# A change to a kernel

A Trainium2 kernel in Tile. Each change is traced through the code before it is run; then its result is given, and at the end why.

## The inputs

From the reference program:

~~~python
D_MODEL = 2048
BATCH = 1
SEQ = 512
DEPTH = 2
N_MIXERS = 2
N_ATTN_LAYERS = (DEPTH + 1) // 2
N_RWKV_LAYERS = DEPTH // 2
N_VRES_LAYERS = max(N_RWKV_LAYERS - 1, 0)
DA_HEAD_DIM = 128
DA_VALUE_DIM = 2 * DA_HEAD_DIM
DA_HEADS = D_MODEL // DA_VALUE_DIM
DA_WIDTH = DA_HEADS * DA_VALUE_DIM
DA_IN_COLS = 4 * DA_WIDTH
ROPE_THETA = 10000.0
Q_BLOCK = 128
RW_HEAD_DIM = 64
RW_HEADS = D_MODEL // RW_HEAD_DIM
RW_WIDTH = RW_HEADS * RW_HEAD_DIM
DECAY_RANK = max(32, int(round(1.8 * D_MODEL ** 0.5 / 32)) * 32)
ICLR_RANK = max(32, int(round(1.8 * D_MODEL ** 0.5 / 32)) * 32)
VRES_RANK = max(32, int(round(1.3 * D_MODEL ** 0.5 / 32)) * 32)
RW_IN_COLS = 4 * RW_WIDTH + DECAY_RANK + ICLR_RANK
RW_SPLITS = [RW_WIDTH, 2 * RW_WIDTH, 3 * RW_WIDTH, 4 * RW_WIDTH, 4 * RW_WIDTH + DECAY_RANK]
GN_EPS = 64e-5
NORM_EPS = 1e-6
kernel_name = "hybrid_diffattn_rwkv7_interleaved"
F32 = jnp.float32
~~~

The reference program's inputs, by name, type and shape:

~~~text
x: float32 [1, 512, 2048]
positions: int32 [1, 512]
norm_w: float32 [2, 2048]
da_w_in: float32 [1, 2048, 8192]
da_q_gain: float32 [1, 128]
da_k_gain: float32 [1, 128]
da_lam_q1: float32 [1, 128]
da_lam_k1: float32 [1, 128]
da_lam_q2: float32 [1, 128]
da_lam_k2: float32 [1, 128]
da_subln_w: float32 [1, 256]
da_w_out: float32 [1, 2048, 2048]
rw_w_in: float32 [1, 2048, 8384]
rw_mu: float32 [1, 8384]
rw_w0: float32 [1, 2048]
rw_decay_up: float32 [1, 96, 2048]
rw_a0: float32 [1, 2048]
rw_iclr_up: float32 [1, 96, 2048]
rw_k_k: float32 [1, 2048]
rw_k_a: float32 [1, 2048]
rw_r_k: float32 [1, 32, 64]
rw_gn_w: float32 [1, 2048]
rw_gn_b: float32 [1, 2048]
rw_w_out: float32 [1, 2048, 2048]
rw_vres_down: float32 [0, 2048, 64]
rw_vres_mu: float32 [0, 64]
rw_v0: float32 [0, 2048]
rw_vres_up: float32 [0, 64, 2048]
~~~

## The kernel

This version passes the check below. Parts that the changes do not touch are left out, as marked.

~~~python
import math
from contextlib import ExitStack
import numpy as np
import concourse.bacc as _bacc
import concourse.bass as bass
import concourse.tile as tile
from concourse import mybir
from concourse._compat import with_exitstack
from concourse.bass_utils import run_bass_kernel_spmd
from concourse.masks import make_identity
F32 = mybir.dt.float32
F32R = mybir.dt.float32r
# ... lines 13 to 19 left out
P = 128
D = 2048
T = 512
KT = D // P
NT = T // P
NH = 8
# ... lines 26 to 30 left out
AHEAD, SCAN, SOLVE = 2000, 5000, 4000
# ... lines 32 to 51 left out
def load_w(g, raw, block, k0, ks, queue=None):
    with g.tc.issue_after(g.last) if g.last and not queue else ExitStack():
        ld = (queue or g.nc.sync).dma_start(out=raw[:, ks, :], in_=block[:, k0 + ks.start : k0 + ks.stop, :])
    g.last = ld.ins if g.last and not queue else g.last
# ... lines 56 to 62 left out
def split_w(g, block, kg, cols, k0, raw=None):
    nc = g.nc
    held = raw is not None and block is not None
    if raw is None:
        raw = g.wraw.tile([P, kg, cols], F32, name="wraw", tag="wraw")
        load_w(g, raw, block, k0, slice(0, kg))
    n = kg // 2
    his, los = [], []
    for k in range(0, kg, n):
        hi = g.wh.tile([P, n, cols], F32R, name="wh", tag="wh")
        lo = g.wl.tile([P, n, cols], F32R, name="wl", tag="wl")
        with ExitStack() as after:
            if held and k0 + k < 4:
                for ins in g.made[k0 + k - 1] if k0 + k else [g.made_prm]:
                    after.enter_context(g.tc.issue_after(ins))
            nc.scalar.copy(hi[:], raw[:, k : k + n])
            g.split = nc.vector.tensor_sub(lo[:], raw[:, k : k + n], hi[:].bitcast(F32)).ins
        his.append(hi)
        los.append(lo)
    return Halves(his, n), Halves(los, n)
# ... lines 83 to 88 left out
class Chain:
    def __init__(self, g, steps, delay=0, at=0, rank=SCAN):
        self.steps, self.wait, self.at, self.rank = steps, delay, at, rank
        g.chains.append(self)
    def step(self, g):
        with g.tc.high_priority(offset=self.rank):
# ... lines 95 to 99 left out
        if self.wait is None:
            g.chains.remove(self)
    def finish(self, g):
        while self.wait is not None:
            with g.tc.issue_after(g.m.ins):
                self.step(g)
class Solve:
# ... lines 107 to 110 left out
    def step(self, g, m=None):
        g.at = m
        with g.tc.high_priority(offset=SOLVE):
            self.wait = next(self.steps, None)
        if self.wait is None:
            g.solve = None
    def finish(self, g):
        while self.wait is not None:
            self.step(g)
# ... lines 120 to 132 left out
def unit_tok(g, aH, aL, block, cols, npp=NT, more=None, late=True):
# ... lines 134 to 136 left out
    KG = 1024 // cols
    m = None
    for k0 in range(0, KT, KG):
        raw, fine = g.first.pop(0) if g.first else (None, False)
# ... lines 141 to 157 left out
    for r0, n, ap in pieces:
# ... lines 159 to 163 left out
    ps = g.ps.tile([P, 512], F32, name="prp", tag="pa", bufs=2)
# ... lines 165 to 198 left out
    for i, nm in enumerate(("da_q_gain", "da_k_gain")):
# ... lines 200 to 258 left out
        with g.tc.high_priority(offset=AHEAD):
# ... lines 260 to 294 left out
def attention(g, h, qkT, qkL, sq, vg, gap, rows=None, yT=None):
    nc, w = g.nc, g.work
    V, VL, G = vg.V, vg.VL, vg.G
    blocks = [Ctx() for _ in range(NT)]
    def scores(t):
        b, N = blocks[t], (t + 1) * P
# ... lines 301 to 304 left out
        for c in range(2):
# ... lines 306 to 314 left out
            nc.scalar.activation(p_[:, :N], s[:, :N], AF.Exp, bias=nb[:, c : c + 1],
                                 scale=sq[:, t, c : c + 1], accum_out=sm[:, c : c + 1])
# ... lines 317 to 323 left out
    def turn(t):
        b, N = blocks[t], (t + 1) * P
# ... lines 326 to 328 left out
        b.at = w.tile([P, 512], F32R, name="at", tag="at", bufs=1)
# ... lines 330 to 378 left out
    g.rowsplit = b.ins
    return hh, hl
class Feed:
    def __init__(self, g, src, n, home, ring=8, first=(6, 4)):
        self.g, self.src, self.n, self.home, self.ring, self.raw, self.rows = g, src, n, home, ring, [], []
        self.load(first[0])
        self.split(first[1])
    def load(self, upto):
        for k in range(len(self.raw), min(upto, self.n)):
            self.raw.append(self.home(k))
            self.g.nc.sync.dma_start(out=self.raw[k], in_=self.src[k * P : (k + 1) * P, :])
# ... lines 390 to 402 left out
        self.pairs, self.i = pairs, i
    def __getitem__(self, k):
        return self.pairs[k][self.i]
KP = 8
GROUPS = ((0, 2), (2, 2), (4, 2), (6, 2))
LOW = {"BKT": 2, "VS": 2, "AR": 3, "BK": 1, "LT": 1, "SX": 3}
QH, VH = 0, 1
class Seven:
# ... lines 411 to 427 left out
        with self.g.tc.high_priority(offset=0):
            self.form_sums(i)
    def form_sums(self, i):
        g, k0 = self.g, GROUPS[i][0]
# ... lines 432 to 450 left out
    def fetch(self, raw, k0, half, h, add=False):
        n = raw.shape[1]
        src = self.win[h, half, :, k0 : k0 + n, :]
        with self.ahead:
            if add:
                self.g.nc.gpsimd.dma_start(out=raw, in_=src, accum_op=ALU.add)
            else:
                self.g.nc.sync.dma_start(out=raw, in_=src)
    @property
    def ahead(self):
        return self.g.tc.high_priority(offset=AHEAD)
    def raw(self, n, k0, half, h):
        with self.ahead:
            raw = self.g.wraw.tile([P, n, 512], F32, name="wraw", tag="wraw")[:]
        self.fetch(raw, k0, half, h)
        return [raw]
# ... lines 467 to 469 left out
    def split(self, raws):
        g, out = self.g, []
        with self.ahead:
            for raw in raws:
                for k in range(raw.shape[1]):
                    hi = g.wh.tile([P, 512], F32R, name="wh", tag="wh")
                    lo = g.wl.tile([P, 512], F32R, name="wl", tag="wl")
                    g.nc.scalar.copy(hi[:], raw[:, k])
                    g.nc.vector.tensor_sub(lo[:], raw[:, k], hi[:].bitcast(F32))
                    out.append((hi, lo))
# ... lines 480 to 484 left out
    def product(self, out, lhs, raw, then=None, first=True, end=True):
        for k, n in GROUPS:
            raws = raw(k, n)
            for i, w in enumerate(self.split(raws)):
                for t in range(2):
                    mm3(self.g.nc, out[t][:], *lhs(k + i, t), w[0][:], w[1][:], first and k + i == 0,
                        end and k + i == KP - 1, self.g, True)
            if then:
                then(k, n, raws)
    def copy(self, out, ps):
        with self.g.tc.high_priority(offset=SCAN):
            for o, x in zip(out, ps):
                self.g.nc.scalar.copy(o[:], x[:])
    def take(self, out, x, y, op=ALU.add):
        with self.g.tc.high_priority(offset=SCAN):
            for o, a, b in zip(out, x, y):
                self.g.nc.vector.tensor_tensor(out=o[:], in0=a[:], in1=b[:], op=op)
    def queries(self, q, last):
# ... lines 503 to 506 left out
        with self.g.tc.high_priority(offset=SCAN):
            norm_qk(self.g, q)
        self.turning = Chain(self.g, keys(self.g, q, qkT, 9), 1, self.g.ticks + (42 if last else 34))
        return qkT
    def first_rows(self):
        g = self.g
        pairs = [g.low.tile([P, 2, T], F32, name="yr", tag=t, bufs=LOW[t]) for t in ("LT", "SX", "SX", "SX")]
        g.feed = Feed(g, g.yd, KT - 2, lambda k: pairs[k // 2][:, k % 2] if k < KP else g.spare(k), 6, (KP, 0))
    def head(self, h):
        g, A, B, U, W, T = self.g, self.A, self.B, self.U, self.W, self.T
        q, q01, q23, held = QK(g, 0), [], [], []
        def tile_of(k, n):
            return [T[:, k : k + n]]
        def grow(k0, half):
            def then(k, n, raws):
                self.fetch(T[:, k : k + n], k0 + k, half, h, True)
            return then
        def renew(k, n, raws):
            if h + 1 < NH:
                self.fetch(T[:, k : k + n], KP + k, QH, h + 1)
        def keep(k, n):
            if k + n < KP:
                held.append(self.raw(n, k, VH, h))
            else:
                q23.extend(q.more(2))
                held.append([x[:, None, :] for x in q23])
                for i, x in enumerate(held[-1]):
                    self.fetch(x, k + i, VH, h)
            return held[-1]
        def widen(k, n, raws):
            for i, x in enumerate(raws):
# ... lines 538 to 540 left out
        P3 = self.rows(KP, 0), lambda k, n: self.raw(n, KP + k, VH, h)
        P4 = self.form("S2"), tile_of, grow(KP, VH)
        P5 = self.rows(KP, 1), tile_of, renew
        P6 = self.form("S1"), lambda k, n: held[k // 2]
        P7 = self.form("S4"), tile_of, grow(0, QH)
        sub = ALU.subtract
        if h == 1:
# ... lines 548 to 550 left out
            self.copy(U, A)
            self.product(A, *P1)
            q01.extend(q.more(2))
            self.copy(q01, B)
            self.take(q01, q01, U, sub)
            self.product(B, *P4)
            self.copy(W, A)
            self.take(W, W, U)
            self.product(A, *P6)
            self.take(q01, q01, B, sub)
            self.take(W, W, B)
            A, B = B, A
        else:
            self.product(B, *P7)
            self.product(A, *P2, end=False)
            q01.extend(q.more(2))
            self.copy(q01, B)
            self.product(B, *P1)
            self.copy(U, A)
            if h == NH - 1:
                self.first_rows()
                P4 = P4[0], P4[1], lambda k, n, raws: [grow(KP, VH)(k, n, raws), g.feed.split(k + n)]
            self.product(A, *P4, first=False)
            self.copy(W, B)
            self.product(B, *P6)
            self.take(q01, q01, A, sub)
            self.take(W, W, A)
        self.product(A, *P5)
        self.take(q01, q01, B)
        self.take(q23, B, W, sub)
# ... lines 581 to 583 left out
        self.take(W, W, A)
        for c in [c for c in g.chains if c is not self.turning]:
            c.finish(g)
        vg = VG(g)
        self.take(U, U, B)
        with g.tc.high_priority(offset=AHEAD if h == NH - 1 else 0):
            for t, x in ((2, W[0]), (3, W[1]), (0, U[0]), (1, U[1])):
                vg.convert(g, t, x)
        self.A, self.B = B, A
        return qkT + (q.sq, vg)
NS = 6
KG = 2
FIRST = {0: 8, 1: 0}
PLAIN = (6, 14)
# ... lines 598 to 609 stand in the diff
        for i, homes in enumerate(self.homes):
# ... lines 611 to 617 stand in the diff
                pool, t, m = tags[0]
                both = pool.tile([P, 2, n, 256], F32R, name="f" + nm, tag=t, bufs=m)
                at = [both[:, 0], both[:, 1]]
            else:
                at = [x[0].tile([P, n, 256], F32R, name="f" + nm, tag=x[1], bufs=x[2])[:] if type(x) is tuple else x
                      for x in tags]
            out = []
            for x in range(KG // n):
                hi, lo, v = at[2 * x], at[2 * x + 1], o[:, x * n : (x + 1) * n]
                nc.scalar.copy(hi, v)
                nc.vector.tensor_sub(lo, v, hi.bitcast(F32))
                out += [(hi[:, k], lo[:, k]) for k in range(n)]
            self.at[nm][i] = out
def add_w(g, raw, w, k0, c):
    g.nc.gpsimd.dma_start(out=raw, in_=w[c // 512, :, k0 : k0 + KG, :], accum_op=ALU.add)
class Blocks:
    def __init__(self, g, w, load, rows, sums, c0, x, acc, Ts, banks, done):
        self.g, self.w, self.load, self.rows, self.sums, self.banks, self.done = g, w, load, rows, sums, banks, done
        self.c1, self.c2, self.x, self.acc, self.Ts = c0, c0 + 512, x, acc, Ts
    def products(self, out, lhs, wt, first, end):
        for k in range(KG):
            for t in range(2):
                aH, aL = lhs(k, t)
                mm3(self.g.nc, out[t][:], aH, aL, wt[0][:, k, :], wt[1][:, k, :], first and k == 0,
                    end and k == KG - 1, self.g, True)
    def block(self, k0, t0):
        return lambda k, t: [x[:, t0 + t * P : t0 + (t + 1) * P] for x in self.rows[k0 + k]]
    def prod(self, out, i, form, raw, first=False, end=False):
        wt = split_w(self.g, None, KG, 512, 0, raw)
        if form in PLACES:
            t, kb = PLACES[form]
            lhs = self.block(FIRST[kb] + i * KG, t * 256)
        else:
            lhs = lambda k, t: [x[:, t * P : (t + 1) * P] for x in self.sums.at[form][i][k]]
        self.products(out, lhs, wt, first, end)
    def plain(self, k0, c, *outs):
# ... lines 654 to 667 stand in the diff
                self.g.nc.vector.tensor_tensor(out=a, in0=a, in1=b[:], op=op)
    def first11(self, i):
        if not i:
            self.X = self.banks(0)
        load_w(self.g, self.Ts[i], self.w[self.c1 // 512], FIRST[0] + i * KG, slice(0, KG))
        self.prod(self.X, i, "11", self.Ts[i], i == 0, i == NS // KG - 1)
        add_w(self.g, self.Ts[i], self.w, FIRST[0] + i * KG, self.c2)
        if i == NS // KG - 1:
            self.take("11", self.X)
    def first12(self, i, bank):
        if not i:
            self.y = self.banks(bank)
        if i < NS // KG:
# ... lines 681 to 719 stand in the diff
        self.done("22")
        self.take("21", X)
        z = self.banks(2)
        for i in range(N):
            if i == last and begin:
                begin(g.m)
# ... lines 726 to 742 stand in the diff
        one.first11(i)
# ... lines 744 to 750 stand in the diff
        two.first11(i)
    two.rest(begin)
def loader(g, w, homes):
    homes = list(homes)
    def load(k0, c):
        homes.append(homes.pop(0))
        pool, tag, bufs = homes[-1]
        raw = pool.tile([P, KG, 512], F32, name="wraw", tag=tag, bufs=bufs)
        load_w(g, raw, w[c // 512], k0, slice(0, KG))
        return raw
    return load
def flat(t):
    n = "abc"[: len(t.shape) - 1]
    n = " ".join(n)
    return t[:].rearrange(f"p {n} -> p ({n})").rearrange("p (k c) -> p k c", k=KG)
def layer0(g, aps):
    nc, tc = g.nc, g.tc
    lx = ExitStack()
    g.lc = lx.enter_context(tc.tile_pool(name="lc0", bufs=1))
    with ExitStack() as cx:
        tmpc = cx.enter_context(tc.tile_pool(name="tmpc", bufs=1))
# ... lines 772 to 775 left out
        def load_x(xt, cs, at):
            with tc.issue_after(g.last) if g.last else ExitStack():
                g.last = nc.sync.dma_start(
                    out=xt[:, :, at], in_=aps["x"][0, :, cs].rearrange("(t p) c -> p t c", p=P)).ins
        def load_first(k0, ks, queue=None):
            return load_w(g, g.first[k0 // 2][0], aps["da_w_in"][0, 0], k0, ks, queue)
        warm = g.ps.tile([P, 512], F32, name="warm", tag="pa", bufs=2)
        def warm_up(n, m=None):
            for _ in range(n):
                with tc.issue_after(m) if m else ExitStack():
                    m = nc.tensor.matmul(warm[:, :P], g.ident[:], g.ident[:], start=True, stop=True).ins
            return m
        with tc.high_priority(offset=AHEAD):
            xs += [xp.tile([P, NT, 512], F32, name=f"x{cb}") for cb in range(4)]
            g.first += [(g.wraw.tile([P, 2, 512], F32, name="wraw", tag="wraw"), i == 0) for i in range(3)]
# ... lines 791 to 795 left out
            on = g.const.tile([P, 1], F32, name="on")
            nc.vector.memset(on[:], 0.0)
            g.on = on
            with tc.issue_after(first):
                nc.scalar.copy(on[:], on[:])
# ... lines 801 to 809 left out
        g.last = None
        g.hH, g.hL, g.made = [], [], []
        def more(n, m):
            for k in range(len(g.hH), min(n, KT)):
                ps = g.ps.tile([P, 512], F32, name="xT", tag="pa", bufs=2)
                cb, c0 = k // 4, k % 4 * P
                for t in range(NT):
                    with tc.issue_after(m.ins if m else warmed):
                        last = nc.tensor.transpose(ps[:, t * P : (t + 1) * P], xs[cb][:, t, c0 : c0 + P], g.ident[:])
                if k == 0:
                    warm_up(7, last.ins)
                with tc.high_priority(offset=AHEAD):
                    g.made.append(make_h(g, ps, k))
        qk0 = unit_tok(g, g.hH, g.hL, aps["da_w_in"][0, 0], 512, more=more)
        sc = g.tmpc.tile([P, NT, 4], F32, name="ssc")
        for cb in range(4):
            for t in range(NT):
                junk = xp.tile([P, 512], F32, name="junkx", tag="junkx")
                with tc.issue_after(g.made[min(4 * cb + 4 + t, KT - 1)][0]):
                    nc.scalar.activation(junk[:], xs[cb][:, t, :], AF.Square, accum_out=sc[:, t, cb : cb + 1])
        nc.vector.reduce_sum(ss[:], sc[:], AX.X)
        nc.vector.tensor_scalar(ss[:], ss[:], 1.0 / D, EPS, ALU.mult, ALU.add)
# ... lines 832 to 835 left out
        with tc.issue_after(g.made[9][0]), tc.issue_after(g.made[9][1]):
# ... lines 837 to 840 left out
        with tc.issue_after(g.made[9][1]):
# ... lines 842 to 846 left out
    with ExitStack() as cx:
        g.work = cx.enter_context(tc.tile_pool(name="work", bufs=2))
# ... lines 849 to 853 left out
        for c in list(g.chains):
            c.finish(g)
        out = VG(g)
        with tc.high_priority(offset=AHEAD):
            for t in range(NT):
                out.convert(g, t, vg[t])
        before = qkT + (q.sq, out)
# ... lines 861 to 867 left out
        Tt = g.work.tile([P, KP, 512], F32, name="Tt", tag="T", bufs=1)
        g.spare = lambda k: Tt[:, (0, 1, 2, 3, 6, 7)[k % 6]]
        feed, rows = g.feed, g.feed.rows
        ch = Chain(g, attention(g, NH - 1, *before, 20, rows, Tt[:, 4:6]), 8)
        g.ssx = g.const.tile([P, NT, 4], F32, name="ssx")
        g.hH, g.hL, xs = [], [], []
        def new_x(cb):
# ... lines 875 to 877 left out
            elif cb == 2:
                xq = Tokens([w.tile([P, 512], F32, name="xq", tag="t1", bufs=4) for _ in range(NT)])
            else:
                both = [w.tile([P, 2, 512], F32, name="xq", tag=t, bufs=1) for t in ("VL", "V")]
                xq = Tokens([x[:, i] for x in both for i in range(2)])
            xs.append(xq)
        def store_x(cb, t):
            xr = xs[cb][:, t, :]
            junk = g.ps.tile([P, 512], F32, name="junkx", tag="pb")
            with tc.high_priority(offset=SCAN):
                nc.scalar.activation(junk[:], xr, AF.Square, accum_out=g.ssx[:, t, cb : cb + 1])
            nc.scalar.dma_start(out=g.xd[t * P : (t + 1) * P, cb * 512 : cb * 512 + 512], in_=xr)
        one = lambda *tags: [(g.const if t[:2] == "dd" else g.low if t in LOW else g.work, t, LOW.get(t, 1))
                             for t in tags]
        homes = ({"S1": one("dd0H", "dd0L"), "S2": one("BKT"), "S4": one("BKT"), "S3": one("VS")},
                 {"S1": one("VS"), "S2": one("AR"), "S4": one("AR"), "S3": one("G")},
                 {"S1": one("BK"), "S2": one("LT"), "S4": one("dd1H", "dd1L"), "S3": one("p0", "p1")})
# ... lines 895 to 901 stand in the diff
            def done(nm):
                for i in range(2):
                    store_x(c0 + PLACES[nm][1], 2 * PLACES[nm][0] + i)
            return done
        def banks(i):
            if i < 2:
                return [g.pp.tile([P, 512], F32, name="pp", tag="pp") for _ in range(2)]
            return [g.ps.tile([P, 512], F32, name="z", tag="pa", bufs=2) for _ in range(2)]
        load = loader(g, aps["da_w_out"], ((g.wraw, "wraw", 3),))
        rs = g.work.tile([P, NT], F32, name="rs1", tag="al", bufs=1)
        ss = g.work.tile([P, NT], F32, name="ss1", tag="yT", bufs=1)
        def scale(cb, t):
            nc.vector.tensor_scalar(xs[cb][:, t, :], xs[cb][:, t, :], rs[:, t : t + 1], None, ALU.mult)
        def normalise(half):
            with tc.high_priority(offset=SOLVE):
                nc.vector.reduce_sum(ss[:, half], g.ssx[:, half], AX.X)
                nc.vector.tensor_scalar(ss[:, half], ss[:, half], 1.0 / D, EPS, ALU.mult, ALU.add)
                rsqrt(g, rs[:, half], ss[:, half], 2, "r4")
                if half.start == 0:
                    for t in range(2):
                        scale(0, t)
        def more_h(n, m):
            for k in range(len(g.hH), min(n, KT)):
                xq, c0 = xs[k // 4], k % 4 * P
                ps = g.ps.tile([P, 512], F32, name="xT", tag="pa", bufs=2)
                for t in range(NT):
                    if c0 == 0 and t >= 2:
                        scale(k // 4, t)
                    with tc.issue_after(m.ins) if m else ExitStack():
                        nc.tensor.transpose(ps[:, t * P : (t + 1) * P], xq[:, t, c0 : c0 + P], g.ident[:])
                with tc.high_priority(offset=AHEAD):
                    make_h(g, ps, KT + k)
        def half_h(k, half, m, bank=(g.ps, "pa", 2)):
            ps = bank[0].tile([P, 512], F32, name="xT", tag=bank[1], bufs=bank[2])
            for i in range(2):
                xq, c0 = xs[(k + i) // 4], (k + i) % 4 * P
                for t in range(2):
                    tt, at = 2 * half + t, (2 * i + t) * P
                    if c0 == 0 and half:
                        scale((k + i) // 4, tt)
                    with tc.issue_after(m.ins) if m else ExitStack():
                        nc.tensor.transpose(ps[:, at : at + P], xq[:, tt, c0 : c0 + P], g.ident[:])
            for i in range(2):
                with tc.high_priority(offset=AHEAD):
                    make_h(g, ps[:, 256 * i : 256 * i + 256], KT + k + i, k + i, half)
        def begin(m):
            normalise(slice(0, 2))
            for k in (0, 2):
                half_h(k, 0, m, (g.pp, "pp", 4))
            for cb in range(1, 4):
                for t in range(2):
                    scale(cb, t)
# ... lines 954 to 960 stand in the diff
        def products(k, wt, s, m):
            for c in range(2):
                wh, wl = [x[:, k % 4, c * RK : (c + 1) * RK] for x in wt]
                m = mm3(nc, pts[c][:RK, s], wh, wl, g.hH[k][:, s], g.hL[k][:, s],
                        k == 0 and s.start == 0, k == KT - 1, g, True)
            return m
        m, wts = g.m, []
        turns = [(k, half) for half in range(2) for k in range(0, KT // 2, 2)]
        for i, (k, half) in enumerate(turns):
            if 0 < i < len(turns) - 1:
# ... lines 971 to 973 left out
            if half == 0 and k % 4 == 0:
                wts.append(split_w(g, lora, 4, 2 * RK, k))
            for kk in (k, k + 1):
                m = products(kk, wts[kk // 4], slice(256 * half, 256 * half + 256), m)
        for k in range(KT // 2, KT):
            if k % 4 == 0:
                wts.append(split_w(g, lora, 4, 2 * RK, k))
# ... lines 981 to 983 left out
        for i in range(2):
# ... lines 985 to 987 left out
            g.dwda.append(split_act(g, m[:RK, :], g.const, f"dd{i}"))
    lx.close()
def make_h(g, ps, col, k=None, half=None):
    nc = g.nc
    if not half:
        g.hH.append(g.hp.tile([P, T], F32R, name="hH", tag="hH"))
        g.hL.append(g.hp.tile([P, T], F32R, name="hL", tag="hL"))
    s = slice(0, T) if half is None else slice(256 * half, 256 * half + 256)
    hh, hl = [x[-1 if k is None else k][:, s] for x in (g.hH, g.hL)]
    w = g.prm_a[:, col : col + 1]
    m = nc.scalar.activation(hh, ps[:], AF.Copy, scale=w)
    d = nc.vector.scalar_tensor_tensor(hl, ps[:], w, hh.bitcast(F32), ALU.mult, ALU.subtract)
    return m.ins, d.ins
def split_act(g, src, pool, tag):
    nc = g.nc
    hh = pool.tile(list(src.shape), F32R, name="sH" + tag, tag=tag + "H", bufs=1)
    hl = pool.tile(list(src.shape), F32R, name="sL" + tag, tag=tag + "L", bufs=1)
    nc.scalar.copy(hh[:], src)
    nc.vector.tensor_sub(hl[:], src, hh[:].bitcast(F32))
    return hh, hl
def unit_chan(g, block, cols, step=P, more=None, behind=(), pts=None):
    nc = g.nc
    n = cols // step
    pts = pts or [g.pp.tile([P, 512], F32, name="pp", tag="pp") for _ in range(n)]
    KG = 8 if cols == P else 4
    m = None
    for k0 in range(0, KT, KG):
        wh, wl = split_w(g, block, KG, cols, k0)
# ... lines 1016 to 1027 left out
def shift_mix(g, ps, rows, mu, omu, tag, bufs=2):
    nc, w = g.nc, g.work
    o_ = w.tile([P, T], F32, name="mix" + tag, tag=tag, bufs=bufs) if tag else g.ys.pop(0)
    nc.scalar.activation(o_[:rows, :], ps[:rows, :], AF.Copy, scale=omu)
    nc.vector.scalar_tensor_tensor(o_[:rows, 1:], ps[:rows, 0 : T - 1], mu, o_[:rows, 1:], ALU.mult, ALU.add)
    return o_
C = 64
NC_ = T // C
HALF = 32
# ... lines 1037 to 1040 left out
def rwkv_consts(g, aps):
# ... lines 1042 to 1045 left out
    pbs = [(16 * i, 16, r16(r)) for i, r in enumerate(rows)]
# ... lines 1047 to 1055 left out
    ps = g.ps.tile([P, 512], F32, name="pt", tag="pa", bufs=2)
# ... lines 1057 to 1061 left out
    nc.vector.tensor_scalar(g.omu[:], g.mu[:], -1.0, 1.0, ALU.mult, ALU.add)
    nc.vector.tensor_scalar(g.omut[:], g.mut[:], -1.0, 1.0, ALU.mult, ALU.add)
    g.prm = {}
    for nm, i, a, b in (("hw0", 0, 0.5, 0.0), ("ha0", 1, 0.5, 0.0), ("kk", 2, 1.0, 0.0), ("nkk", 2, -1.0, 0.0),
# ... lines 1066 to 1068 left out
        nc.vector.tensor_scalar(o[:], pb[:, 16 * i : 16 * i + 16], a, b, ALU.mult, ALU.add)
        g.prm[nm] = o
        yield 1
    for nm, first, second in (("bk_s0", "hkk", "hka"), ("bk_b0", "hkk", "omka"),
                              ("bk_s1", "hka", "hkk"), ("bk_b1", "omka", "hkk")):
# ... lines 1074 to 1078 left out
def rwkv_masks(g):
# ... lines 1080 to 1083 left out
    g.TT = [c.tile([P, NC_, 2, C], F32, name=f"TT{i}") for i in range(2)]
    for TT in g.TT:
        nc.gpsimd.memset(TT[:], 0.0)
# ... lines 1087 to 1096 left out
    bones = g.work.tile([P, P], F32, name="bones", tag="X", bufs=1)
# ... lines 1098 to 1103 left out
class Pair:
    done, now, scale = False, False, None
# ... lines 1106 to 1112 left out
def soon(g, pieces=None):
# ... lines 1114 to 1116 left out
def stage1(g, j, k, up):
# ... lines 1118 to 1120 left out
    ch = lambda ap: ap.rearrange("p (c t) -> p c t", c=NC_)
    th = []
    for i, nm in enumerate(("hw0", "ha0")):
        (uH, uL), (xH, xL) = up, g.dwda[i]
        ps = g.ps.tile([P, 512], F32, name="pt", tag="pb", bufs=2)
# ... lines 1126 to 1136 left out
    p.BK = g.low.tile([P, NC_, 2, C], F32, name="BK", tag="BK", bufs=1)
# ... lines 1138 to 1155 left out
    def scales():
        for i in range(2):
            nc.scalar.activation(p.BK[:, :, i, :], ch(tha[:]), AF.Identity, bias=col(f"bk_b{i}"),
                                 scale=col(f"bk_s{i}"))
# ... lines 1160 to 1178 left out
def gram(g, j, p):
    nc, w, BK = g.nc, g.work, p.BK
# ... lines 1181 to 1190 left out
    with g.tc.high_priority(offset=AHEAD):
# ... lines 1192 to 1209 left out
    ps = g.ps.tile([P, 512], F32, name="pt", tag="pb", bufs=2)
# ... lines 1211 to 1234 left out
    ps = g.ps.tile([P, 512], F32, name="pt", tag="pb", bufs=2)
# ... lines 1236 to 1243 left out
def t_solve(g, j, p):
# ... lines 1245 to 1247 left out
    LT = g.low.tile([P, HALF, HALF], F32, name="LT", tag="LT", bufs=1)
# ... lines 1249 to 1283 left out
def t_first(g, j, p):
    nc, w = g.nc, g.work
    p.solve.finish(g)
    p.X = w.tile([P, NC_, HALF], F32, name="X", tag="X", bufs=1)
    p.px = px = g.ps.tile([P, 512], F32, name="px", tag="pd", bufs=1)
    N = NC_ * HALF
# ... lines 1290 to 1293 left out
    for _, _, _, hi in BLOCKS:
        nc.scalar.copy(p.X[hi], px[hi, :N].rearrange("p (c s) -> p c s", c=NC_))
    for h, b0, _, _ in BLOCKS:
        r_ = slice(b0, b0 + C)
        nc.scalar.copy(p.G[r_, :, 0, h, :], p.AR[r_, :, 0, :])
def t_second(g, j, p):
    nc, TT, px = g.nc, g.TT[j % 2], p.px
    N = NC_ * HALF
# ... lines 1302 to 1305 left out
    for h, b0, lo, _ in BLOCKS:
# ... lines 1307 to 1311 left out
    ps = g.ps.tile([P, 512], F32, name="pt", tag="pd", bufs=1)
# ... lines 1313 to 1320 left out
    p.VS = g.low.tile([P, NC_, 2, C], F32, name="VS", tag="VS", bufs=2)
    ps = g.ps.tile([P, 512], F32, name="pt", tag="pd", bufs=1)
# ... lines 1323 to 1335 left out
def gated(g, j, p, gt, last=False):
# ... lines 1337 to 1352 left out
def scan_pair(g, j, p, gap, gap_s, others):
    nc, w, VS = g.nc, g.work, p.VS
    both = lambda ap: ap.rearrange("p h n -> p (h n)")
# ... lines 1356 to 1358 left out
    for c in range(NC_):
# ... lines 1360 to 1383 left out
        for h, r_ in HEADS:
            s_ = sm[r_, o + h * C : o + h * C + C]
            if c:
                g.state = nc.vector.scalar_tensor_tensor(VS[r_, c + 1, h, :], s_, p.gam[r_, c : c + 1], Sg[r_, :],
                                                         ALU.mult, ALU.add)
# ... lines 1389 to 1395 left out
    with g.tc.high_priority(offset=AHEAD):
        normal(g, p)
def outputs(g, j, p):
    nc = g.nc
    p.Y = [g.ps.tile([P, 512], F32, name="Y", tag="pc", bufs=2) for _ in range(2)]
    place = lambda h, c: p.Y[h][c % 2 * C : c % 2 * C + C, c // 2 * C : c // 2 * C + C]
    for c in range(NC_):
        for h, _ in HEADS:
# ... lines 1404 to 1409 left out
def centre(g, p):
# ... lines 1411 to 1413 left out
    for h in range(2):
        yg = Y[h][:, : NT * C].rearrange("p (t n) -> p t n", t=NT)
        nc.vector.reduce_sum(s1[:, :, h], yg, AX.X)
        nc.vector.tensor_scalar(s1[:, :, h], s1[:, :, h], 1.0 / C, None, ALU.mult)
        nc.vector.tensor_sub(p.yc[:, h::2, :], yg, s1[:, :, h : h + 1].to_broadcast([P, NT, C]))
def normal(g, p):
    nc, w, yc = g.nc, g.work, p.yc
    NG = 2 * NT
    sq = g.low.tile([P, NG, C], F32, name="ysq", tag="LT", bufs=1)
    nc.scalar.activation(sq[:], yc[:], AF.Square)
    var = g.small.tile([P, NG], F32, name="var", tag="var")
    nc.vector.reduce_sum(var[:], sq[:], AX.X)
    nc.vector.tensor_scalar(var[:], var[:], 1.0 / C, GN_EPS, ALU.mult, ALU.add)
    rs = g.small.tile([P, NG], F32, name="rsg", tag="rsg")
    rsqrt(g, rs[:], var[:], NG, "r8")
    def scale():
        nc.vector.tensor_mul(yc[:], yc[:], rs[:, :, None].to_broadcast([P, NG, C]))
    p.scale = scale
    if p.now:
        p.scale()
def finish_y(g, j, p):
    p.done = True
    nc, yc = g.nc, p.yc
    ps = g.ps.tile([P, 512], F32, name="pt", tag="pd", bufs=1)
# ... lines 1438 to 1440 left out
    nc.vector.scalar_tensor_tensor(p.y[:], ps[:], g.prm["hgw"][:, j : j + 1], p.y[:], ALU.mult, ALU.add)
def layer1(g, aps):
    nc, tc = g.nc, g.tc
    with ExitStack() as cx:
        g.lc = cx.enter_context(tc.tile_pool(name="lc1", bufs=1))
        g.work = cx.enter_context(tc.tile_pool(name="work1", bufs=2))
        rwkv_masks(g)
        w = g.work
        g.ys = [w.tile([P, T], F32, name="y", tag="y", bufs=4) for _ in range(4)]
        pairs = []
        def proj(i, j, **k):
            return unit_chan(g, aps["rw_w_in"][i, j], P, **k)[0]
        def begin(j, turns=()):
            c0 = j * P
            u = g.wraw.tile([RK, 2, P], F32, name="upw", tag="wraw")
# ... lines 1456 to 1458 left out
            pairs.append(stage1(g, j, shift_mix(g, proj(1, j, behind=turns), P, *mus(g, 1, j), "k", 1),
                                up))
        def receptances(j):
            def piece(f, i, p):
                def follow(m):
                    with tc.high_priority(offset=SCAN), tc.issue_after(m.ins):
                        f(g, i, p)
                return follow
            behind = [(39 if j == 1 else 39, lambda m: norms(g, j, pairs[j], m))]
            if j:
                behind += [(27 if j > 1 else 45, lambda m: [mask_gram(g, pairs[j - 1], h, m) for h in range(2)]),
                           (18 if j == 1 else 12, piece(t_first, j - 1, pairs[j - 1])),
                           (39 if j == 1 else 33, piece(t_second, j - 1, pairs[j - 1]))]
            return shift_mix(g, proj(0, j, behind=behind), P, *mus(g, 0, j), "r", 1)
        begin(0)
        r = receptances(0)
        for j in range(D // P):
            p = pairs[j]
            if j:
                others = [(1, lambda p=p: turn_keys(g, p, 0)), (2, lambda p=p: turn_keys(g, p, 4)),
                          (4, lambda p=p: turn_values(g, p))]
                if j > 1:
                    others.append((5 if j + 1 < D // P else 3, lambda i=j - 2: finish_y(g, i, pairs[i])))
                gaps = (6, 7) if j == 1 else (7, 8) if j < D // P - 1 else (5, 6)
                chain(g, j - 1, pairs[j - 1], 3 if j > 1 else 22, *gaps, others)
            ar = stage2(g, j, r, p)
            for q in pairs[j - 2 : j - 1] if j > 1 else ():
                q.now = True
                if q.scale:
                    with tc.issue_after(ar.ins):
                        q.scale()
            p.now = j + 2 >= D // P
            def behind(m, j=j, p=p):
                if j > 1:
                    pairs[j - 2].chain.finish(g)
                with tc.issue_after(m.ins):
# ... lines 1495 to 1497 left out
            if j + 1 == D // P:
                hooks.append((39, lambda m, p=p: [mask_gram(g, p, h, m) for h in range(2)]))
# ... lines 1500 to 1504 left out
            if j + 1 < D // P:
                begin(j + 1, turns)
            def finished(m, i=j - LAG):
                with tc.issue_after(m.ins):
                    gated(g, i, pairs[i], held)
                g.ys.extend((held, pairs[i].y))
            if j:
                gps = proj(3, j - 1, behind=[(36, finished)] if j >= LAG else ())
                held = gate(g, j - 1, gps, None)
# ... lines 1514 to 1516 left out
        gts = [held, gate(g, j, proj(3, j), "E")]
        feed = Feed(g, g.yd2, KT - 2, lambda k: w.tile([P, T], F32, name="yr", bufs=1, tag=(
            "r", "k", "th0", "th1", "l", "f", "xH", "xL")[k % 8])[:])
        rows = feed.rows
        def all_rows(n, m):
            feed(n, m)
            q = pairs[j - 1]
            if n >= 10 and not q.done:
                q.chain.finish(g)
                with tc.issue_after(m.ins):
                    finish_y(g, j - 1, q)
                    gated(g, j - 1, q, gts[0], True)
        def last_rows(m):
            rows.append(split_row(g, gts[0][:]))
            p.chain.finish(g)
            finish_y(g, j, p)
            gated(g, j, p, gts[1], True)
            rows.append(split_row(g, gts[1][:]))
        one = lambda *tags: [(g.low if t in LOW else w, t, {"y": 4}.get(t, LOW.get(t, 1))) for t in tags]
# ... lines 1536 to 1546 stand in the diff
                if nm not in acc:
                    t = early if nm == "11" else "AR"
                    acc[nm] = g.low.tile([P, 2, 512], F32, name="acc", tag=t, bufs=3)
                return [acc[nm][:, i, :] for i in range(2)]
            def done(nm):
                t, c = PLACES[nm]
                for i, a in enumerate(acc_of(nm)):
                    r0, c1 = (2 * t + i) * P, c0 + 512 * c
                    nc.scalar.dma_start(out=aps["out"][r0 : r0 + P, c1 : c1 + 512], in_=a)
            return acc_of, done
        def banks(i):
# ... lines 1558 to 1570 stand in the diff
    g.nc, g.tc = nc, tc
    g.last, g.first, g.ticks = None, [], 0
    g.chains, g.later, g.soon, g.late, g.state, g.solve = [], [], [], [], None, None
    g.hp = ctx.enter_context(tc.tile_pool(name="hp", bufs=16))
    g.wh = ctx.enter_context(tc.tile_pool(name="whp", bufs=4))
    g.wl = ctx.enter_context(tc.tile_pool(name="wlp", bufs=4))
    g.low = ctx.enter_context(tc.tile_pool(name="low", bufs=1))
    g.const = ctx.enter_context(tc.tile_pool(name="const", bufs=1))
    g.wraw = ctx.enter_context(tc.tile_pool(name="wrawp", bufs=3))
    g.small = ctx.enter_context(tc.tile_pool(name="small", bufs=3))
    dr = ctx.enter_context(tc.tile_pool(name="dr", bufs=1, space=DRAM))
    g.yd = dr.tile([D, T], F32, name="yd")
    g.yd2 = dr.tile([D, T], F32, name="yd2")
# ... lines 1584 to 1587 left out
    for n, layer in ((4, layer0), (2, layer1)):
        with tc.tile_pool(name="pp", bufs=n, space=PSUM) as g.pp, \
                tc.tile_pool(name="ps", bufs=1, space=PSUM) as g.ps:
            layer(g, aps)
_INS = ["x", "positions", "norm_w", "da_w_in", "da_q_gain", "da_k_gain", "da_lam_q1", "da_lam_k1", "da_lam_q2",
        "da_lam_k2", "da_subln_w", "da_w_out", "rw_w_in", "rw_mu", "rw_w0", "rw_decay_up", "rw_a0", "rw_iclr_up",
        "rw_k_k", "rw_k_a", "rw_r_k", "rw_gn_w", "rw_gn_b", "rw_w_out"]
ORDERS = {1: (1, 0, 2), 2: (2, 1, 0, 3), 3: (2, 3, 1, 0, 4), 4: (4, 2, 1, 0, 3, 5)}
def kernel(**inputs):
    nc = _bacc.Bacc("TRN2", target_bir_lowering=False, num_devices=1, dynamic_dma_scratch_size=1024)
    arrays, aps = {}, {}
# ... lines 1599 to 1604 left out
    for n in ("da_w_out", "rw_w_out"):
# ... lines 1606 to 1610 left out
        aps[n] = nc.dram_tensor(f"in_{n}_dram", a.shape, mybir.dt.from_np(a.dtype), kind="ExternalInput").ap()
# ... lines 1612 to 1616 left out
~~~

## The check

Each version is built for the chip and then run in the instruction-level simulator with its race detector on. The run must end, and the outputs must be finite and agree with the reference within bounds. A version can fail by a data race, a semaphore race, a deadlock, NaN or inf, wrong values, a read of memory that it has not written, or a refusal by the build. The simulator fills memory that was never written with NaN and refuses most reads of bytes that still belong to an earlier tile. Tile gives a tile its slot at its first write; tiles of one tag take their slots in the order in which the code first writes them, while other ready work may be reordered; a deadlock over slots is found when the kernel is built.

## Change 1, to the kernel above

~~~diff
--- before.py
+++ after.py
@@ -598,12 +598,13 @@
 PLACES = {"11": (0, 0), "12": (0, 1), "21": (1, 0), "22": (1, 1)}
 class Forms:
     def __init__(self, g, src, raws, homes):
-        self.g, self.src, self.raws, self.homes = g, src, raws, homes
+        self.g, self.src, self.raws, self.homes = g, src, list(raws), homes
         self.at = {nm: [None] * len(homes) for nm in ("S1", "S2", "S3", "S4")}
     def load(self, i):
+        self.raws[i] = self.raws[i]()
         for r, kb in zip(self.raws[i], (0, 1)):
             k0 = FIRST[kb] + i * KG
-            self.g.nc.gpsimd.dma_start(
+            self.g.nc.sync.dma_start(
                 out=r, in_=self.src[k0 * P : (k0 + KG) * P, :].rearrange("(k p) t -> p k t", p=P))
     def make(self, nm):
         nc = self.g.nc
@@ -611,7 +612,8 @@
             (a, b), (c, d) = [(r[:, :, 0:256], r[:, :, 256:512]) for r in self.raws[i]]
             o, x, y, op = {"S1": (d, b, d, ALU.subtract), "S2": (d, d, a, ALU.subtract),
                            "S4": (c, c, d, ALU.add), "S3": (b, a, b, ALU.subtract)}[nm]
-            nc.vector.tensor_tensor(out=o, in0=x, in1=y, op=op)
+            with self.g.tc.issue_after(self.g.rowsplit):
+                nc.vector.tensor_tensor(out=o, in0=x, in1=y, op=op)
             tags = homes[nm]
             n = KG if len(tags) < 2 * KG else 1
             if len(tags) == 1:
@@ -654,14 +656,12 @@
         wt = split_w(self.g, None, KG, 512, 0, self.load(k0, c))
         for out, t0, first, end in outs:
             self.products(out, self.block(k0, t0), wt, first, end)
-    def copy(self, nm, ps, sign=1.0):
-        nc, (t, c) = self.g.nc, PLACES[nm]
-        with self.g.tc.high_priority(offset=SCAN):
-            for i in range(2):
-                nc.scalar.activation(self.acc(nm)[i], ps[i][:], AF.Copy, scale=sign)
+    def want(self, *names):
+        for nm in names:
+            t, c = PLACES[nm]
+            for i, a in enumerate(self.acc(nm)):
                 r0 = (2 * t + i) * P
-                nc.gpsimd.dma_start(out=self.acc(nm)[i], accum_op=ALU.add,
-                                    in_=self.x[r0 : r0 + P, self.c1 + c * 512 : self.c2 + c * 512])
+                self.g.nc.sync.dma_start(out=a, in_=self.x[r0 : r0 + P, self.c1 + c * 512 : self.c2 + c * 512])
     def take(self, nm, ps, op=ALU.add):
         with self.g.tc.high_priority(offset=SCAN):
             for a, b in zip(self.acc(nm), ps):
@@ -681,39 +681,40 @@
             self.prod(self.y, i, "12", self.load(FIRST[1] + i * KG, self.c1), i == 0)
         else:
             self.plain(PLAIN[0], self.c1, (self.y, 0, False, True))
-            self.copy("11", self.y)
     def rest(self, begin=None, then=lambda nm: None):
         g, w, c1, c2, Ts, X = self.g, self.w, self.c1, self.c2, self.Ts, self.X
         N = NS // KG
         last = N - 1
         y, z = self.banks(1), self.banks(2)
         self.plain(PLAIN[0], c1, (z, 256, True, False))
+        self.want("21", "22")
         self.plain(PLAIN[1], c1, (y, 0, True, True), (z, 256, False, True))
         self.take("11", y)
         self.done("11")
-        self.copy("21", z)
+        self.take("21", z)
         then("S2")
         y, z = self.banks(1), self.banks(2)
         for i in range(N):
             self.prod(y, i, "S1", Ts[i], i == 0, i == last)
             add_w(g, Ts[i], w, FIRST[1] + i * KG, c2)
-        self.copy("22", y)
+        self.take("22", y)
         then("S4")
-        for n, k0 in enumerate(PLAIN):
-            self.plain(k0, c2, (z, 256, n == 0, n == 1), (y, 0, False, False))
-        self.take("22", z)
+        self.plain(PLAIN[0], c2, (z, 256, True, False), (y, 0, False, False))
+        self.want("12")
         for i in range(N):
             self.prod(X, i, "S2", Ts[i], end=i == last)
             add_w(g, Ts[i], w, FIRST[1] + i * KG, c1)
-        self.copy("12", X, -1.0)
+        self.take("12", X, ALU.subtract)
         then("S3")
         b22 = []
         for i in range(N):
             b22.append(self.load(FIRST[1] + i * KG, c2)[:])
-            self.prod(y, i, "S4", b22[i], end=i == last)
+            self.prod(y, i, "S4", b22[i])
             add_w(g, b22[i], w, FIRST[0] + i * KG, c2)
+        self.plain(PLAIN[1], c2, (z, 256, False, True), (y, 0, False, True))
         self.take("12", y)
         self.done("12")
+        self.take("22", z)
         for i in range(N):
             self.prod(X, i, "S3", b22[i], end=i == last)
         self.take("22", X, ALU.subtract)
@@ -726,17 +727,20 @@
             self.prod(z, i, "22", Ts[i], i == 0, i == last)
         self.take("21", z)
         self.done("21")
-def outputs_of(g, one, two, feed, finish, begin=None):
+def outputs_of(g, one, two, feed, finish, soon, begin=None):
     def pace(n):
         feed(4 + n // 2, g.m)
     N, s = NS // KG, 0
     for i in range(N + 1):
-        for x, (b, bank) in enumerate(((two, 0), (one, 1))):
+        for b, bank in ((one, 1), (two, 0)):
             pace(s)
+            if i == N - 1 and b is two:
+                b.want("11")
             b.first12(i, bank)
             s += KG
-        if i == 1:
+        if i == 1 and soon:
             one.sums.load(0)
+    two.take("11", two.y)
     for i in range(N):
         pace(s)
         pace(s + 1)
@@ -744,7 +748,12 @@
         s += KG
         if i:
             one.sums.load(i)
+        else:
+            one.want("11")
+            one.take("11", one.y)
     finish(g.m)
+    if not soon:
+        one.sums.load(0)
     one.sums.make("S1")
     one.rest(then=one.sums.make)
     for i in range(N):
@@ -895,7 +904,8 @@
         for cb in range(4):
             new_x(cb)
         sx = [g.low.tile([P, KG, 512], F32, name="frow", tag="SX", bufs=LOW["SX"])[:] for _ in range(3)]
-        sums = Forms(g, g.yd, ((sx[0], sx[1]), (sx[2], Tt[:, 6:8]), (Tt[:, 0:2], Tt[:, 2:4])), homes)
+        raws = ((sx[0], sx[1]), (sx[2], Tt[:, 6:8]), (Tt[:, 0:2], Tt[:, 2:4]))
+        sums = Forms(g, g.yd, [lambda r=r: r for r in raws], homes)
         def acc_of(c0):
             return lambda nm: [xs[c0 + PLACES[nm][1]][:, 2 * PLACES[nm][0] + i, :] for i in range(2)]
         def done_of(c0):
@@ -954,7 +964,7 @@
         T2 = g.low.tile([P, KG, 512], F32, name="T2", tag="AR", bufs=LOW["AR"])[:]
         pairs = [Blocks(g, aps["da_w_out"], load, rows, sums, 512 * c, aps["x"][0], acc_of(c),
                         [flat(g.C), flat(g.S), T2], banks, done_of(c)) for c in (0, 2)]
-        outputs_of(g, *pairs, feed, lambda m: ch.finish(g), begin)
+        outputs_of(g, *pairs, feed, lambda m: ch.finish(g), True, begin)
         normalise(slice(2, 4))
         pts = [g.ps.tile([P, 512], F32, name="lora", tag=tag) for tag in ("pb", "pc")]
         lora = aps["rw_lora"]
@@ -1536,11 +1546,12 @@
         homes = ({"S1": one("BKT"), "S2": one("BKT"), "S4": one("l", "f"), "S3": one("y", "y")},
                  {"S1": one("VS"), "S2": one("VS"), "S4": one("xH", "xL"), "S3": one("y", "y")},
                  {"S1": one("th0", "th1"), "S2": one("r", "k"), "S4": one("E", "thg"), "S3": one("yc", "v")})
-        frow = [[g.low.tile([P, KG, 512], F32, name="frow", tag=t, bufs=1)[:] for t in ("LT", "BK")]]
-        for _ in range(2):
+        def narrow():
+            return [g.low.tile([P, KG, 512], F32, name="frow", tag=t, bufs=1)[:] for t in ("LT", "BK")]
+        def wide():
             both = w.tile([P, 2, KG, 512], F32, name="frow", tag="G1", bufs=2)
-            frow.append([both[:, i] for i in range(2)])
-        sums = Forms(g, g.yd2, frow, homes)
+            return [both[:, i] for i in range(2)]
+        sums = Forms(g, g.yd2, (narrow, wide, wide), homes)
         def sides(c0, early):
             acc = {}
             def acc_of(nm):
@@ -1558,13 +1569,13 @@
             if i == 0:
                 return [g.pp.tile([P, 512], F32, name="pp", tag="pp") for _ in range(2)]
             return [g.ps.tile([P, 512], F32, name="pt", tag=("pb", "pc")[i - 1], bufs=2) for _ in range(2)]
-        Ts = [flat(x) for x in g.TT] + [g.low.tile([P, KG, 512], F32, name="T2", tag="SX", bufs=3)[:]]
+        Ts = [flat(g.TT[0]), g.low.tile([P, KG, 512], F32, name="T2", tag="SX", bufs=3)[:], flat(g.TT[1])]
         load = loader(g, aps["rw_w_out"], ((g.wraw, "wraw", 3),))
         two = []
         for c0 in (0, 1024):
             acc_of, done = sides(c0, "SX")
             two.append(Blocks(g, aps["rw_w_out"], load, rows, sums, c0, g.xd, acc_of, Ts, banks, done))
-        outputs_of(g, *two, all_rows, last_rows)
+        outputs_of(g, *two, all_rows, last_rows, False)
 @with_exitstack
 def body(ctx, tc, nc, aps):
     g = Ctx()
~~~

### Trace

1. Hunks in order.
 - `Forms`: `raws` become callables that `load(i)` calls. The row loads move from the gpsimd queue to sync.
 - `make`: the form's `tensor_tensor` is issued after `g.rowsplit`.
 - `copy` goes and `want` comes: a plain sync DMA of the residual into the accumulator, in place of a ScalarE copy plus an accumulating DMA.
 - `first12` and `rest`: the copies become takes. `plain(PLAIN[1], c2, ...)` moves from before the S2 loop to after the S4 loop. `take("22", z)` moves down with it.
 - `outputs_of`: the block order changes, `want("11")` and `take("11")` are placed there, and `soon` picks when `load(0)` runs.
 - Layer 0: callables over existing views, and `soon=True`.
 - Layer 1: `narrow` and `wide` allocate late (tags LT, BK, G1), `Ts` is reordered so that the SX tile is second, and `soon=False`.

2. `Forms` callables. In layer 0, `[lambda r=r: r for r in raws]` binds each pair by default argument, so no late binding occurs. Each index is loaded once: 0 at `i == 1` of the first loop, then 1 and 2 in the second loop. `self.raws[i]` is therefore a callable exactly once and a pair of views in `make`. In layer 1 `narrow()` runs at `load(0)` after `finish`, and `wide()` runs twice against `bufs=2`. `make("S1")` comes after all three loads in both layers.

3. Residual arithmetic. The old "12" was -X + x + y. The new one is `want` (x), `take("12", X, ALU.subtract)`, `take("12", y)`, which gives the same sum. "21" and "22" were ps + x and still are. For "11", block two has `want` at `i == N-1`, then `take("11", two.y)` after the loop. Block one has `want("11")` and then `take("11", one.y)` after `first11(0)`. Each accumulator is written by DMA before the first in-place add. Operands are legal: VectorE takes one PSUM input and one SBUF input, and the DMA touches DRAM and SBUF only.

4. PSUM banks at the start. Does the swapped order starve `pp`? In layer 1 there are two `pp` slots: `two.first12(i, 0)` takes both at i = 0, and `take("11", two.y)` stands before `one.first11(0)` calls `banks(0)`. The slots are free by then. In layer 0 there are four: one.y and two.y hold them, and X waits on two.y's take, which precedes it in the code. No circular wait arises here.

5. SX in layer 1, 3 slots. First writes come in the order two.want("11"), one.want("11"), then `T2` as `Ts[1]` in `first11(1)`. That makes three tiles for three slots, once earlier users are done. The reordered `Ts` agrees with that sequence.

6. PSUM group flags in `rest`. y starts with S1 at i = 0 and is taken into "22". It then receives PLAIN[0] with `first=False`, S4 at i = 0..2, and PLAIN[1] with end. By the Trainium skill's page on PSUM, a matmul without `first_mm` adds where the bit is set, and the last flag has no effect on the hardware. So y still accumulates S1 + plain + S4. z starts at PLAIN[0] and ends at PLAIN[1], before `take("22", z)`. The sums match the old ones.

7. The `wraw` tag across the moved `plain`. Both layers use `loader(g, ..., ((g.wraw, "wraw", 3),))`, so every `self.load` takes a `[P, KG, 512]` tile of a tag with three slots. With NS = 6 and KG = 2, N = 3. By hand:
 - i = 0: `b22.append(self.load(FIRST[1] + 0, c2)[:])` takes slot a. S4 splits it and `add_w` adds into it.
 - i = 1: slot b, likewise.
 - i = 2: slot c, likewise.
 - `self.plain(PLAIN[1], c2, ...)` evaluates `self.load(14, c2)`, a fourth `wraw` tile.

8. Is any of a, b, c free for the fourth? The later loop `self.prod(X, i, "S3", b22[i], end=i == last)` reads all three through `split_w`. A slot is released only after all accessors of its tile, so slot a waits for the S3 split of `b22[0]`.

9. Could the scheduler run that S3 split ahead of the plain one, freeing slot a? The S3 split writes fresh tiles: `g.wh.tile(..., tag="wh")` and `g.wl.tile(..., tag="wl")`. The plain split writes tiles of the same two tags earlier in the code, and tiles of one tag are first written in code order. Its `nc.scalar.copy(hi[:], raw[:, k : k + n])` needs the fourth raw tile loaded. So the load of the fourth raw waits for the release of b22[0]; that release waits for the S3 split; the S3 split's `wh` tile waits for the plain split's `wh` tile; and that one waits for the load. The cycle closes. Four `wh` buffers do not help, since the block is one of order and not of count.

10. Does the old code escape this? There both plains ran before the S2 loop, with no b22 tile alive. The three b22 tiles then filled the three slots exactly, and nothing was loaded until S3 had read them. The move is what creates the fourth live tile. In `split_w`, `raw` is the tile that `self.load` returned, so no other path supplies the raw tile. The printed lines show no other `wraw` home.

11. Remaining places. `issue_after(g.rowsplit)` adds an edge to an instruction traced in `attention`, before `make`. Whether layer 1 renews it is in left-out lines. AR in layer 1: one's "21", "22" and "12" take three slots. Two's wants come later and wait for one's `done` stores, which precede them in the code. G1's other users are left out. None of these is needed for the finding.

12. Weighing. The slot cycle is met in the first `rest` call of layer 0, on every schedule that keeps first writes of a tag in code order. It does not depend on timing. No data race or wrong sum was found that would come earlier. The forecast is that the build's slot allocation stops with a deadlock on `wraw` against `wh`/`wl`.

Verdict before the run: it deadlocks (chance of passing: 3 in 100).

### Result

The version deadlocked.

~~~text
DeadlockException: Deadlock detected!
Tile wraw_9206 (needed by I-9207, InstDMACopy from kernel.py::54) is waiting for a slot of tag 'wraw' (without tag= or offset=, a tile's tag is its name) of pool 'wrawp' (bufs=3); all of that tag's slots are held by wraw_9137, wraw_9160, wraw_9183.
Tile VS_10830 (needed by I-11148, InstMemset from kernel.py::1368) is waiting for a slot of tag 'VS' (without tag= or offset=, a tile's tag is its name) of pool 'low' (bufs=2); all of that tag's slots are held by fS1_8848, fS3_9125.
If the tiles on a line above must be live at the same time, raise bufs= for their tag or give some of them another tag.
  line 1624, in kernel: with tile.TileContext(nc) as tc:
~~~

## Trying a fix

Steps 7 to 9 found this fault. The needed `wraw_9206` is the fourth raw tile, of `plain(PLAIN[1], c2, ...)`; the holders `wraw_9137`, `wraw_9160` and `wraw_9183` are the three `b22` tiles. The `VS` line likely follows. The plain product must load before `b22` fills `bufs=3`.

~~~diff
--- before.py
+++ after.py
@@ -707,10 +707,10 @@
         self.take("12", X, ALU.subtract)
         then("S3")
+        self.plain(PLAIN[1], c2, (z, 256, False, True), (y, 0, False, False))
         b22 = []
         for i in range(N):
             b22.append(self.load(FIRST[1] + i * KG, c2)[:])
-            self.prod(y, i, "S4", b22[i])
+            self.prod(y, i, "S4", b22[i], end=i == last)
             add_w(g, b22[i], w, FIRST[0] + i * KG, c2)
-        self.plain(PLAIN[1], c2, (z, 256, False, True), (y, 0, False, True))
         self.take("12", y)
         self.done("12")
~~~

The plain raw tile is now split before the third `b22` tile needs its slot, so at most three `wraw` tiles must live together. Split tiles keep a code order without a cycle. `y` and `z` receive the same products, and `y` ends with the last S4. The remaining risk is a fault hidden in the later part, chiefly the late `LT`, `BK` and `G1` tiles of layer 1, whose other users are partly left out. Passing is the likelier outcome. Chance of passing: 82 in 100.

The patched version passed the check.

The pass confirms that the build no longer stops over `wraw` and that the kept hunks hold together in the simulator; the patched version was not run on a chip, and no hunk was tested alone. The patch cures the fault for the check. It gives up one part of the change, the place of `plain(PLAIN[1], c2, ...)` after the S4 loop, but keeps it after the S2 loop. By the same count of live tiles, a place just before the third `b22` load should also do; that was not run.

## Why change 1 failed

The rule that decides is the check's own: tiles of one tag are first written in code order. A slot, besides, stays taken until the last use of its tile, which for the `b22` tiles is the split for S3. Before the change, both plain products of `c2` stood ahead of the S2 loop, where no `b22` tile was alive, so the three slots sufficed.

On a chip. The build stops while the instructions are being ordered, so no program exists and nothing reaches a chip.

The trace in hindsight. The forecast before the first run was right, and steps 7 to 9 decided it; they hold. The placement in the first `rest` call of layer 0 is supported by `fS3_9125`, numbered just before `wraw_9137`, and by a `VS` tile that waits on forms. The trace did not predict that `VS` line; it went away with the same patch, which fits a consequence of the stall. Step 11 left open whether layer 1 renews `g.rowsplit` and who else uses `G1`. The runs do not answer either question, but the patched version left both unchanged and passed.

To carry over. When a load from a pool tag is moved past a loop that keeps tiles of that tag for a later reader, count the tiles alive at the new place against `bufs`. If they fill it, check whether the later reader can run first, including the order of first writes in the tags it shares with the moved code.
